# A change to a kernel

A Trainium2 kernel in raw Bass. Each change is traced through the code before it is run; then its result is given, and at the end why.

## The inputs

From the reference program:

~~~python
D_MODEL = 1024
BATCH = 1
SEQ = 256
DEPTH = 2
N_MEM = 256
HEAD_DIM = 64
MIX_WIDTH = D_MODEL
MEM_HEADS = 4
MEM_WIDTH = MEM_HEADS * HEAD_DIM
MAIN_WIDTH = MIX_WIDTH - MEM_WIDTH
SB_HEADS = MAIN_WIDTH // HEAD_DIM
CONV_WIDTH = 3
D_FF = -(-8 * D_MODEL // (3 * 256)) * 256
N_A_LAYERS = DEPTH // 2
N_B_LAYERS = DEPTH - N_A_LAYERS
BLOCK_Q = 128
EPS = 1e-6
CHUNK = 64
N_META = 16
Q_BLOCK = 128
N_MIXERS = 3
NEG_INF = -1e30
REL_BUCKETS = 32
REL_MAX_DIST = 128
REL_HEADS = 16
D_FF_2 = 2816
A_HEADS = 8
A_HD = 64
A_VD = 2 * A_HD
B_HEADS = 16
B_Q_RANK = 256
B_KV_RANK = 256
B_VD = 64
IDX_HEADS = 8
IDX_DIM = 64
TOPK_MAX = 256
C_Q_HEADS = 16
C_KV_HEADS = 2
C_GROUP = C_Q_HEADS // C_KV_HEADS
C_HD = 64
WINDOW = 128
WINDOW_CHUNKS = -(-WINDOW // CHUNK)
C_BEHIND = WINDOW_CHUNKS * CHUNK
_drawn_inputs = setup_inputs
def setup_inputs(seed=0):
    out = dict(first_inputs(seed))
    for name, value in second_inputs(seed + 1).items():
        if name != "x":
            out[name + "_2"] = value
    return out
def setup_inputs(seed=0):
    import zlib
    import numpy as np
    out = dict(_drawn_inputs(seed))
    spreads = {}
    factors = {'kv_norm': 2.742, 'mem_norm': 5.979, 'b_q_norm_2': 8.0}
    for name, (base, spread) in spreads.items():
        noise = np.random.default_rng([zlib.crc32(name.encode()), seed]).standard_normal(out[name].shape)
        drawn = base * np.exp(spread * noise) if base else spread * noise
        out[name] = __import__('jax').numpy.asarray(drawn.astype(out[name].dtype))
    for name, factor in factors.items():
        out[name] = (out[name] * factor).astype(out[name].dtype)
    return out
~~~

## The kernel

This version passes the check below. Parts that the changes do not touch are left out, as marked.

~~~python
from contextlib import ExitStack
import numpy as np
import concourse.bass as bass
from concourse import mybir
F32 = mybir.dt.float32
F32R = mybir.dt.float32r
ACT = mybir.ActivationFunctionType
ALU = mybir.AluOpType
AX = mybir.AxisListType
P = 128
D = 1024
KT = D // P
SEQ = 256
META = 16
TOK = META + SEQ
REAL = slice(META, TOK)
ALL = slice(0, TOK)
F = 2816
FT = F // P
HD = 64
MAIN = 768
MT = MAIN // P
MEM = 256
EPS = 1e-6
HEADS = 16
# ... lines 26 to 33 left out
LOG = KEYS_A + TOK + META
# ... lines 35 to 41 left out
G_MIX, G_KV, G_MEM, G_FFN, G_FINAL, G_FFN1, G_LNMIX, G_FFN2 = 0, 16, 24, 32, 48, 56, 72, 88
G_FIRST = G_FFN
G_CONV, G_LATENT, G_BQ = 104, 122, 126
class Stage:
    def __init__(self, name, count, dmas, size):
        self.name, self.count, self.dmas, self.size, self.first = name, count, dmas, size, None
# ... lines 48 to 51 left out
        for st in stages:
# ... lines 53 to 72 left out
def two_blocks(nc, A, out):
    st, chunks = plan()
    ctx = ExitStack()
    def sb(name, shape, dt=F32, where=ctx):
# ... lines 77 to 79 left out
    with ctx:
# ... lines 81 to 86 left out
        rstd, lnv, ssq, sq = sb("rstd", [P, TOK]), sb("lnv", [P, TOK]), sb("ssq", [P, TOK]), sb("sq", [P, 2, TOK])
        ident, ones, halves, tri = (sb(n, [P, P]) for n in ("ident", "ones", "halves", "tri"))
        eps, gains, small = sb("eps", [P, 1]), sb("gains", [P, P]), sb("small", [P, 4])
        lamb, lprod = sb("lamb", [P, 4, HD]), sb("lprod", [P, 2, HD])
        dots, edots, lam = sb("dots", [P, 2]), sb("edots", [P, 2]), sb("lam", [P, 1])
        vis = sb("vis", [P, LOGB])
        with ExitStack() as one:
# ... lines 94 to 99 left out
            with ExitStack() as ph:
                xin, memin = sb("xin", [P, 2, D], F32, ph), sb("memin", [P, 2, D], F32, ph)
                metain = sb("metain", [META, D], F32, ph)
                vecs, vecs2 = sb("vecs", [P, P], F32, ph), sb("vecs2", [4, P], F32, ph)
# ... lines 104 to 111 left out
        bias = sb("bias", [P, HEADS, LOG])
# ... lines 113 to 140 left out
        bank = ctx.enter_context(nc.psum_tensor("bank", [P, 8, 512], F32))
# ... lines 142 to 144 left out
        head_ready, rest_ready = sem("head_ready"), sem("rest_ready")
        weights_used, drained = sem("weights_used"), sem("drained")
        parts, parts_read = sem("parts"), sem("parts_read")
        x_in, mem_in, meta_in, vec_first, vec_in = (sem(n) for n in ("x_in", "mem_in", "meta_in", "vec_first", "vec_in"))
# ... lines 149 to 151 left out
        vecs_turned, gains_ready, meta_turned = sem("vecs_turned"), sem("gains_ready"), sem("meta_turned")
        turned, x_set = sem("turned"), sem("x_set")
        lam_dots, lam_exp, lam_ready = sem("lam_dots"), sem("lam_exp"), sem("lam_ready")
        sq_ready, ssq_ready, xg_hi_ready, xg_ready = sem("sq_ready"), sem("ssq_ready"), sem("xg_hi_ready"), sem("xg_ready")
        stats_done, ln_done, rstd_ready = sem("stats_done"), sem("ln_done"), sem("rstd_ready")
# ... lines 157 to 175 left out
        xg = (xg_hi, xg_lo)
        prep_cols = [slice(0, MEM)] + [REAL] * 5 + [ALL] * 5 + [REAL]
# ... lines 178 to 182 left out
        PREPS = len(prep_cols)
        xg_first = [KT * sum(bool(t) for t in prep_targets[:e]) for e in range(PREPS + 1)]
        def width(c):
            return c.stop - c.start
        def tile(t, d, c):
            if isinstance(d, int):
                return t[:, d, c]
            return t[:, bass.ds(d, 1), c].rearrange("p a t -> p (a t)")
        def column(t, d):
            return t[:, d:d + 1] if isinstance(d, int) else t[:, bass.ds(d, 1)]
        def across(ap, n):
            return ap.unsqueeze(1).broadcast_to([ap.shape[0], n, ap.shape[1]])
        def landed_at(stage, i, s):
            return chunks.landed[stage.first + s] + 16 * stage.dmas * i
# ... lines 197 to 202 stand in the diff
                self.prep = feeds - 1
                self.hi, self.lo, self.gate, self.up, self.act_cols = hi, lo, gate, up, act_cols
                self.ups, self.downs = st[f"up{n}"], st[f"down{n}"]
                self.acts = FT * n
        one_mem = (act1_hi, act1_lo, gate1, up1, slice(0, SEQ))
        two_mem = (act2_hi, act2_lo, gate2, up2, ALL)
        last_mem = (act2_hi, act2_lo, gate2, up2, slice(0, SEQ))
        ffns = [FeedForward(0, REAL, 3, 1.0, *one_mem), FeedForward(1, REAL, 5, 1.0, *one_mem),
                FeedForward(2, ALL, 7, 0.5, *two_mem), FeedForward(3, ALL, 9, 0.5, *two_mem),
                FeedForward(4, ALL, 10, 0.5, *two_mem), FeedForward(5, REAL, 12, 0.5, *last_mem)]
        order_one = [6, 7, 0, 1, 2, 3, 4, 5]
        outs = [(st["wo0"], 2, REAL, order_one), (st["wo1"], 4, REAL, order_one),
# ... lines 215 to 220 left out
        def _(sp):
# ... lines 222 to 228 left out
            def free(stage, c):
                g = stage.first + c
                if not isinstance(g, int) or g >= 2:
                    sp.wait_ge(rest_ready, g - 1)
            def load(stage, c, s, *sources):
                slot = (stage.first + s) % 2
                free(stage, c)
                for q, src in enumerate(sources):
                    sp.dma_start(part(slot, q), src).then_inc(landed[slot], 16)
# ... lines 238 to 243 stand in the diff
                    load(outs[n][0], c, c % 2, pick(v, 2 * c), pick(v, 2 * c + 1))
            def feed_forward(f, gate, up, down):
                with sp.Fori(0, FT // 2) as i:
                    for s in range(2):
                        load(f.ups, 2 * i + s, s, pick(gate, 2 * i + s), pick(up, 2 * i + s))
                v = tiles(down)
                with sp.Fori(0, KT // 2) as i:
                    for s in range(2):
                        slot = (f.downs.first + s) % 2
# ... lines 253 to 258 stand in the diff
            mixer(st["conv"], (a_in, 0), (a_in, MT), (a_in, 2 * MT))
            out_projection(0, A["w_o"][0])
            feed_forward(ffns[0], tiles(A["w_gate"][0]), tiles(A["w_up"][0]), A["w_down"][0])
            mixer(st["mem1"], (mkv[1], 0), (mkv[1], 2), (b_in, MT))
            mixer(st["stick"], (b_in, 0), (wkv, 0), (wkv, MT))
            out_projection(1, A["w_o"][1])
            feed_forward(ffns[1], tiles(A["w_gate"][1]), tiles(A["w_up"][1]), A["w_down"][1])
            def second_ffn(n, wi, wo):
                feed_forward(ffns[n], tiles(wi, 0, F), tiles(wi, F, 2 * F), wo)
            second_ffn(2, A["ffn1_wi_2"][0], A["ffn1_wo_2"][0])
            aw = tiles(A["a_w_in_2"][0])
# ... lines 270 to 276 left out
            for q in range(2):
                sp.dma_start(part(slot, q), bw[:, :, q * P:(q + 1) * P]).then_inc(landed[slot], 16)
            sp.dma_start(part(slot, 2)[:, :, 0:8], bw[:, :, 576:584]).then_inc(landed[slot], 16)
            sp.dma_start(part(slot, 2)[:, :, 8:P], bw[:, :, 0:P - 8]).then_inc(landed[slot], 16)
            free(win, 1)
            for q in range(2):
                sp.dma_start(part(1 - slot, q), bw[:, :, 256 + q * P:256 + (q + 1) * P]).then_inc(landed[1 - slot], 16)
            for q in range(2):
                sp.dma_start(part(1 - slot, 2)[:, :, q * HD:(q + 1) * HD], bw[:, :, 512:576]).then_inc(landed[1 - slot], 16)
# ... lines 286 to 294 left out
            for t in range(2):
                sp.wait_ge(out_a, t + 1)
                sp.wait_ge(out_v, t + 1)
                sp.dma_start(out[0, t * P:(t + 1) * P, :], ot[:, t, :]).then_inc(stored, 16)
            sp.wait_ge(stored, 32)
        @block.gpsimd
        def _(gp):
# ... lines 302 to 320 left out
            def clear_ssq(e):
                if e:
                    gp.wait_ge(stats_done, e)
                settle(gp.memset(ssq[:, :], 0.0))
            def sum_squares(e, d, s):
# ... lines 326 to 329 left out
                gp.tensor_tensor(ssq[:, c], ssq[:, c], sq[:, s, c], ALU.add).then_inc(ssq_ready, 1)
# ... lines 331 to 340 left out
            gp.dma_start(rbT[:, :], A["rel_bias_2"].rearrange("b h -> h b"), allow_slow_non_contiguous=True).then_inc(rb_in, 16)
# ... lines 342 to 347 left out
            def feed_forward(f):
                with gp.Fori(0, FT // 2) as i:
                    for s in range(2):
                        c = 2 * i + s
                        gate, up = f.gate[:, s, f.act_cols], f.up[:, s, f.act_cols]
                        gp.wait_ge(silu_ready, f.acts + c + 1)
                        gp.wait_ge(drained, f.ups.first + c + 1)
                        gp.tensor_tensor(up, gate, up, ALU.mult).then_inc(act_full, 1)
# ... lines 356 to 362 left out
            gp.wait_ge(weights_used, st["mem1"].first)
# ... lines 364 to 368 left out
            gp.dma_start(skewed.rearrange("q h n -> h q n"), bass.AP(scratch.tensor, 0, [[SPAN, HEADS], [0, P], [1, SPAN]])).then_inc(rows_copied, 16)
            gp.wait_ge(y_ready, 2 * KT)
            gp.memset(bias[:, :, COL_M], 0.0).then_inc(bias_cleared, 1)
            gp.wait_ge(bias_cleared, 1)
            gp.wait_ge(rows_copied, 16)
            for col, q0, rows in ((COL_A, META, P), (COL_B, META + P, P), (COL_M, 0, META)):
                gp.dma_start(bias[0:rows, :, col], bass.AP(skewed.tensor, TOK - 1 - q0,
                             [[HEADS * SPAN - 1, rows], [SPAN, HEADS], [1, width(col)]])).then_inc(bias_in, 16)
# ... lines 377 to 380 left out
            gp.memset(bias[0:HD, :, KEYS_A + TOK - HD:KEYS_A + TOK], NEG).then_inc(bias_ready, 1)
# ... lines 382 to 386 left out
            gp.wait_ge(weights_used, st["win"].first + 1)
            for r in range(2):
                gp.dma_start(uv[:, r, :, :], A["b_w_uv_2"][0][:, r * P:(r + 1) * P, :].rearrange("h p n -> p h n")).then_inc(uv_in, 16)
# ... lines 390 to 401 left out
        def _(act):
# ... lines 403 to 407 left out
            def tables(name):
                act.preload_act_table_set(name)
            def split(stage, pair, s):
                g, slot = stage.first + 2 * pair + s, (stage.first + s) % 2
                act.wait_ge(landed[slot], landed_at(stage, pair, s))
                if not isinstance(g, int) or g >= 2:
                    act.wait_ge(weights_used, g - 1)
                act.activation(w_hi[slot][:, 0:stage.size], raw[slot][:, 0:stage.size], ACT.Copy).then_inc(head_ready, 1)
            def split_ahead(g):
                if g + 2 < len(chunks.at):
                    split(*place(g + 2))
            def prepare(e, d, s, src):
                n = KT * e + d
                if not isinstance(n, int) or n >= 2:
                    act.wait_ge(ssq_ready, n - 1)
                act.activation(sq[:, s, prep_cols[e]], src, ACT.Square).then_inc(sq_ready, 1)
                for t, (hi, _, gain, c) in enumerate(prep_targets[e]):
                    ins = act.activation(tile(hi, d, c), src, ACT.Copy, scale=column(gains, gain + d))
                    if t == len(prep_targets[e]) - 1:
# ... lines 427 to 467 stand in the diff
            act.activation(edots[:, :], dots[:, :], ACT.Exp).then_inc(lam_exp, 1)
            def values_turned(n):
                act.wait_ge(v_turned, n + 1)
                act.activation(vn[:, :, :], bank[:, 6, 0:2 * P].rearrange("p (a b) -> p a b", b=P), ACT.Copy).then_inc(v_ready, 1)
            def mem_chain(u):
                act.wait_ge(m_max, u + 1)
                for q in range(4):
                    ins = act.activation(pm[:, q, :], bank[:, 4 + q // 2, (q % 2) * MEM:(q % 2 + 1) * MEM], ACT.Exp,
                                         bias=nm1[:, q:q + 1], accum_out=sm1[:, q:q + 1])
                ins.then_inc(m_exp, 1)
                values_turned(attends("mem", u))
                act.wait_ge(m_turned, u + 1)
                act.activation(ptm[:, :, :], bank[:, 6:8, :], ACT.Copy).then_inc(m_pt, 1)
            def stick_chain(u):
# ... lines 482 to 484 left out
                act.activation(sl[:, :, :], sl[:, :, :], ACT.Ln, bias=ones[:, 0:1]).then_inc(s_log, 1)
# ... lines 486 to 488 left out
            def pair_end(n, d):
                act.wait_ge(o_done, n + 1)
                act.activation(y_hi[:, d, REAL], bank[:, 3, 0:SEQ], ACT.Copy).then_inc(y_hi_ready, 1)
            def first_mixers(layer):
                m = st[f"mem{layer}"]
                for c in range(2 + MT):
# ... lines 495 to 501 left out
                    else:
                        act.wait_ge(y_full, c - 1)
                        act.activation(y_hi[:, c - 2, REAL], cy[:, c % 2, :], ACT.Copy).then_inc(y_hi_ready, 1)
            def diff_mixer():
                first = st["diff"].first
                for i in range(10):
                    h, b = i - 1, i - 2
                    if 0 <= h < 8:
# ... lines 510 to 512 left out
                        act.activation(aln[:, :, :], aln[:, :, :], ACT.Exp, scale=-0.5).then_inc(a_rms, 1)
                    if b >= 0:
                        act.wait_ge(a_turned, b + 1)
                        act.activation(apt[:, :], bank[:, 3, 0:384], ACT.Copy)
                        act.activation(apt0[:, :], bank[0:META, 4, 0:TOK], ACT.Copy).then_inc(a_pt, 1)
                        act.wait_ge(a_o, b + 1)
                        act.activation(osq[:, :], bank[:, 5, 0:TOK], ACT.Square).then_inc(a_osq, 1)
                    if 0 <= h < 8:
                        act.wait_ge(a_vt, h + 1)
                        act.activation(avn[0:META, 0, :], bank[0:META, 4, 0:P], ACT.Copy)
                        act.activation(avn[:, 1:3, :], bank[:, 4, P:3 * P].rearrange("p (a b) -> p a b", b=P), ACT.Copy).then_inc(a_v, 1)
# ... lines 524 to 528 left out
                    if b >= 0:
                        act.wait_ge(a_osum, b + 1)
                        settle(act.activation(oln[:, :], bank[:, 3, 0:TOK], ACT.Ln, bias=eps[:, 0:1], scale=1.0 / P))
                        act.activation(oln[:, :], oln[:, :], ACT.Exp, scale=-0.5).then_inc(a_orms, 1)
                    if i < 8:
                        act.wait_ge(parts_read, 2 * mixer_order(st["diff"], i) + 2)
                        act.activation(asq[:, :, :], aqkv[:, i % 2, 0:2, :], ACT.Square).then_inc(a_sq, 1)
                    if b >= 0:
                        act.wait_ge(a_oy, b + 1)
                        act.activation(y_hi[:, b, :], oy[:, :], ACT.Copy).then_inc(y_hi_ready, 1)
            def index():
                win, uqi = st["win"].first, st["uqi"].first
                act.wait_ge(drained, win + 1)
# ... lines 542 to 545 left out
                act.activation(rcq[:, 0:SEQ], rcq[:, 0:SEQ], ACT.Exp, scale=-0.5).then_inc(i_rcq, 1)
                act.wait_ge(i_cq, 1)
                act.activation(cq_hi[:, :, :], cq[:, :, :], ACT.Copy).then_inc(i_cq_hi, 1)
                act.wait_ge(drained, win + 2)
# ... lines 550 to 555 left out
                act.activation(rck[:, :], rck[:, :], ACT.Exp, scale=-0.5).then_inc(i_rms, 1)
                split_ahead(win + 1)
                split_ahead(uqi)
                for h in range(8):
# ... lines 560 to 562 left out
                    act.activation(rel[:, h % 2, :], bank[:, (5, 6, 7, 0)[h % 4], 0:LOGB], ACT.Relu, scale=HD ** -0.5).then_inc(i_rel, 1)
                n = 0
                for t, keys in enumerate(KEY_TILES):
                    for half in range(2):
                        act.wait_ge(i_vb, n + 1)
                        k = width(keys)
                        act.activation(vb[0:k, t, half * 512:(half + 1) * 512], bank[0:k, 1 + half, :], ACT.Copy).then_inc(i_vb_out, 1)
                        n += 1
            def pick_mixer():
                index()
                first = st["uq"].first
                for i in range(10):
                    c, b = i - 1, i - 2
                    if 0 <= c < 8:
                        act.wait_ge(b_sums, c + 1)
                        settle(act.activation(lq[:, :], bank[:, 2, 0:4], ACT.Ln, bias=eps[:, 0:1], scale=1.0 / 256))
                        act.activation(rq[:, :], lq[:, :], ACT.Exp, scale=-0.5).then_inc(b_rq, 1)
                    if b >= 0:
                        act.wait_ge(b_turned, b + 1)
                        act.activation(bpt[:, :, :], bank[:, 5:7, 0:384], ACT.Copy)
                        act.activation(bpt0[:, :, :], bank[0:META, 7, :].rearrange("p (e q) -> p e q", e=2), ACT.Copy).then_inc(b_pt, 1)
# ... lines 584 to 590 left out
                    if i < 8:
                        act.wait_ge(drained, first + i + 1)
                        act.activation(qs[:, :, :], qa[:, :, :], ACT.Square).then_inc(b_sq, 1)
                    if b >= 0:
                        act.wait_ge(b_o, b + 1)
                        act.activation(y_hi[:, b, REAL], bank[:, 2, HD:HD + SEQ], ACT.Copy).then_inc(y_hi_ready, 1)
                    if i < 8:
                        split_ahead(first + i)
            def out_projection(n):
                stage, e, c, _ = outs[n]
                for d in range(KT):
                    act.wait_ge(drained, stage.first + d // 2 + 1)
# ... lines 603 to 605 left out
            def feed_forward(f):
                ups, downs = f.ups, f.downs
                inverse_rms(f.prep)
                tables("silu_and_others")
                def up(c, s, stage, pair, parity):
                    split(stage, pair, parity)
                    act.wait_ge(gate_ready, f.acts + c + 1)
                    gate = f.gate[:, s, f.act_cols]
                    act.activation(gate, gate, ACT.Silu).then_inc(silu_ready, 1)
                    act.wait_ge(act_full, f.acts + c + 1)
                    act.activation(tile(f.hi, c, f.act_cols), f.up[:, s, f.act_cols], ACT.Copy).then_inc(act_hi_ready, 1)
                with act.Fori(0, FT // 2 - 1) as i:
                    for s in range(2):
# ... lines 619 to 624 stand in the diff
                        prepare(f.feeds, d, s, tile(x, d, f.cols))
                with act.Fori(0, KT // 2 - 1) as i:
# ... lines 627 to 635 stand in the diff
            inverse_rms(3)
            first_mixers(1)
            out_projection(1)
# ... lines 639 to 646 stand in the diff
            out_projection(2)
            feed_forward(ffns[3])
            feed_forward(ffns[4])
            inverse_rms(10)
            pick_mixer()
            out_projection(3)
            feed_forward(ffns[5])
            for t in range(2):
                act.wait_ge(out_turned, t + 1)
                act.activation(ot[:, t, 0:512], bank[:, 2 * t, :], ACT.Copy).then_inc(out_a, 1)
        @block.vector
        def _(v):
# ... lines 659 to 662 left out
                v.wait_ge(v_step, steps[0])
            def split(stage, pair, s):
                g, slot, n = stage.first + 2 * pair + s, (stage.first + s) % 2, stage.size
                v.wait_ge(head_ready, g + 1)
                v.tensor_tensor(w_lo[slot][:, 0:n], raw[slot][:, 0:n], w_hi[slot][:, 0:n].bitcast(F32), ALU.subtract).then_inc(rest_ready, 1)
            def split_ahead(g):
                if g + 2 < len(chunks.at):
                    split(*place(g + 2))
            def prepare(e, d, s, src):
                if prep_targets[e]:
                    v.wait_ge(xg_hi_ready, xg_first[e] + d + 1)
                for t, (hi, lo, gain, cols) in enumerate(prep_targets[e]):
                    ins = v.scalar_tensor_tensor(out=tile(lo, d, cols), in0=src, scalar=column(gains, gain + d),
                                                 in1=tile(hi, d, cols).bitcast(F32), op0=ALU.mult, op1=ALU.subtract)
# ... lines 677 to 693 stand in the diff
            settle(v.tensor_copy(small[:, 0:3], bank[:, 6, P:P + 3]))
            v.tensor_scalar(small[:, 0:1], small[:, 0:1], 0.8, None, ALU.mult)
            v.tensor_scalar(small[:, 1:2], small[:, 1:2], HD ** -0.5, None, ALU.mult).then_inc(gains_ready, 1)
            v.wait_ge(meta_turned, 1)
            v.tensor_copy(x[:, :, 0:META], bank[:, 5, 0:KT * META].rearrange("p (d m) -> p d m", m=META))
            v.tensor_tensor(lprod[:, 0, :], lamb[:, 0, :], lamb[:, 1, :], ALU.mult)
            settle(v.tensor_tensor(lprod[:, 1, :], lamb[:, 2, :], lamb[:, 3, :], ALU.mult))
# ... lines 701 to 704 left out
            def take(stage, u, p, to, src, factor, scale=None):
                if p < 2:
                    v.wait_ge(parts, 2 * mixer_order(stage, u) + p + 1)
                else:
                    v.wait_ge(weights_used, stage.first + u + 1)
# ... lines 710 to 713 left out
                ins.then_inc(parts_read if p < 2 else drained, 1)
            def mem_chain(u, take):
                v.wait_ge(m_scores, u + 1)
                v.tensor_reduce(nm1[:, :], bank[:, 4:6, :].rearrange("p e (t m) -> p (e t) m", m=MEM), AX.X, ALU.max, negate=True).then_inc(m_max, 1)
# ... lines 718 to 740 left out
            def pair_end(y_n, d):
                v.wait_ge(y_hi_ready, y_n + 1)
                v.tensor_tensor(y_lo[:, d, REAL], bank[:, 3, 0:SEQ], y_hi[:, d, REAL].bitcast(F32), ALU.subtract).then_inc(y_ready, 1)
# ... lines 744 to 752 left out
            def first_mixers(layer, e):
                m, main = st[f"mem{layer}"], st["stick" if layer else "conv"]
                y0 = KT * layer
                v.wait_ge(rstd_ready, e + 1)
                if not layer:
                    v.memset(cu[:, :, 0:2], 0.0)
                def take_part(u, p):
                    if u < 2:
                        factor, scale = (rstd_m[:, :], None) if p < 2 else (rstd[:, REAL], HD ** -0.5)
# ... lines 762 to 766 left out
                for c in range(2 + MT):
# ... lines 768 to 778 left out
                    else:
                        v.wait_ge(drained, m.first + c + 1)
# ... lines 781 to 785 left out
                        v.tensor_tensor(y_lo[:, c - 2, REAL], cy[:, c % 2, :], y_hi[:, c - 2, REAL].bitcast(F32), ALU.subtract).then_inc(y_ready, 1)
                        next_part(2)
            def diff_mixer():
                stage = st["diff"]
                tiles = tuple(enumerate((COL_A, COL_B, COL_M)))
                v.wait_ge(rstd_ready, 8)
# ... lines 792 to 831 left out
            def index():
# ... lines 833 to 857 left out
                v.wait_ge(weights_used, uqi + 1)
                v.tensor_copy(qi[:, :, :], bank[:, 3:5, :].rearrange("p a (b q) -> p (a b) q", q=SEQ)).then_inc(drained, 1)
# ... lines 860 to 889 left out
            def read_queries(c):
                v.wait_ge(weights_used, st["uq"].first + c + 1)
                v.tensor_copy(qa[:, :, :], bank[:, 0:2, :].rearrange("p a (b q) -> p (a b) q", q=SEQ)).then_inc(drained, 1)
# ... lines 893 to 928 left out
            def out_projection(n):
                stage, e, c, _ = outs[n]
                for i in range(4):
                    v.wait_ge(weights_used, stage.first + i + 1)
                    add_to_x(2 * i, 2 * (i % 2), c, 1.0)
                    add_to_x(2 * i + 1, 2 * (i % 2) + 1, c, 1.0).then_inc(drained, 1)
# ... lines 935 to 937 left out
            def feed_forward(f):
                ups, downs, e = f.ups, f.downs, f.feeds
                n = width(f.cols)
                v.wait_ge(rstd_ready, f.prep + 1)
                if f.acts:
                    v.wait_ge(act_ready, f.acts)
                def up(c, s, first, stage, pair):
                    v.wait_ge(weights_used, ups.first + c + 1)
                    if not first:
                        v.wait_ge(act_ready, f.acts + c - 1)
                    v.tensor_tensor(f.gate[:, s, f.act_cols], bank[:, 2 * s, 0:n], rstd[:, f.cols], ALU.mult).then_inc(gate_ready, 1)
                    v.tensor_tensor(f.up[:, s, f.act_cols], bank[:, 2 * s + 1, 0:n], rstd[:, f.cols], ALU.mult).then_inc(drained, 1)
                    split(stage, pair, s)
                for s in range(2):
                    up(s, s, True, ups, 1)
                with v.Fori(1, FT // 2 - 1) as i:
                    for s in range(2):
                        up(2 * i + s, s, False, ups, i + 1)
                for s in range(2):
                    up(FT - 2 + s, s, False, downs, 0)
                def down(d, s):
                    v.wait_ge(weights_used, downs.first + d + 1)
                    add_to_x(d, 4 + s, f.cols, f.scale).then_inc(drained, 1)
                    if e < PREPS:
                        prepare(e, d, s, tile(x, d, f.cols))
                with v.Fori(0, KT // 2 - 1) as i:
# ... lines 964 to 972 stand in the diff
            feed_forward(ffns[0])
            first_mixers(1, 3)
            out_projection(1)
            feed_forward(ffns[1])
            v.wait_ge(rstd_ready, 6)
            for d in range(KT):
                v.scalar_tensor_tensor(out=x[:, d, REAL], in0=x[:, d, REAL], scalar=gains[:, G_FINAL + d:G_FINAL + d + 1],
                                       in1=rstd[:, REAL], op0=ALU.mult, op1=ALU.mult).then_inc(x_set, 1)
# ... lines 981 to 986 stand in the diff
            feed_forward(ffns[3])
            feed_forward(ffns[4])
            pick_mixer()
            out_projection(3)
            feed_forward(ffns[5])
            for t in range(2):
                v.wait_ge(out_turned, t + 1)
                v.tensor_copy(ot[:, t, 512:D], bank[:, 2 * t + 1, :]).then_inc(out_v, 1)
        @block.tensor
        def _(pe):
            mm = pe.matmul
            def product(to, slot, at, moving, cols, order=range(KT), before=None, start=True, stop=True):
                hi, lo = moving
                for i, k in enumerate(order):
                    if before:
                        before(i, k)
                    w = slice(at + k * P, at + (k + 1) * P)
                    mm(to, lhsT=w_hi[slot][:, w], rhs=hi[:, k, cols], start=start and i == 0, stop=False)
                    mm(to, lhsT=w_hi[slot][:, w], rhs=lo[:, k, cols], start=False, stop=False)
                    ins = mm(to, lhsT=w_lo[slot][:, w], rhs=hi[:, k, cols], start=False, stop=stop and i == len(order) - 1)
                return ins
            def operand(e):
                return lambda i, k: pe.wait_ge(xg_ready, xg_first[e] + i + 1)
            def stats(e):
                c = prep_cols[e]
# ... lines 1012 to 1040 stand in the diff
                for d in range(KT):
                    ins = turn(bank[:, 5, d * META:(d + 1) * META], metain[:, d * P:(d + 1) * P], META)
                ins.then_inc(meta_turned, 1)
            def half(e):
                return slice(HD * e, HD * (e + 1))
            def turn_values(g, q):
                pe.wait_ge(drained, g + 1)
                for t in range(2):
                    ins = turn(bank[:, 6, t * P:(t + 1) * P], qkv[:, q, 2, t * P:(t + 1) * P])
                ins.then_inc(v_turned, 1)
            def mem_steps(u, g, q, mixer, y_n):
                def scores():
                    pe.wait_ge(drained, g + 1)
# ... lines 1054 to 1058 left out
                def turn_probs():
                    pe.wait_ge(m_probs, u + 1)
                    pe.wait_ge(v_ready, attends("mem", u) + 1)
# ... lines 1062 to 1102 left out
            def mixer_part(stage, u, p, moving, cols, before=None):
                g, n = stage.first + u, mixer_order(stage, u)
                if p == 0:
                    pe.wait_ge(rest_ready, g + 1)
                if p == 2 or n in (0, 8, 16):
                    if g:
                        pe.wait_ge(drained, g)
                else:
                    pe.wait_ge(parts_read, 2 * n - 1 + p)
                product(bank[:, p, 0:width(cols)], g % 2, p * KT * P, moving, cols, before=before).then_inc(parts if p < 2 else weights_used, 1)
            def first_mixers(layer, e):
# ... lines 1114 to 1116 left out
                for u in range(3 + MT):
                    g, n = m.first + u, KT * layer + u
                    for p in range(3):
                        if steps[p] and p == 0:
                            steps[0]()
                        if n == 0 and p == 2:
                            other_inputs()
                        if u < 2:
                            mixer_part(m, u, p, *(mems if p < 2 else own), before=operand(e) if u == 0 and p == 2 else None)
                        elif u < 2 + MT:
# ... lines 1127 to 1133 stand in the diff
                    if u < 2:
                        steps = mem_steps(2 * layer + u, g, u % 2, mixer_order(m, u), n)
                    else:
                        steps = stick_steps(u - 2, g, u % 2, mixer_order(main, u - 2), n) if layer and u < 2 + MT else [None] * 4
            def diff_steps(h):
                q = h % 2
                def sums():
                    pe.wait_ge(a_sq, h + 1)
# ... lines 1142 to 1146 left out
                def turn_values():
                    pe.wait_ge(drained, st["diff"].first + h + 1)
# ... lines 1149 to 1171 left out
                def outputs():
# ... lines 1173 to 1177 left out
                    mm(bank[:, 5, META + P:TOK], lhsT=avn[:, 2, :], rhs=apt[:, SEQ:384], start=False, stop=True).then_inc(a_o, 1)
                def out_sums():
                    pe.wait_ge(a_osq, h + 1)
                    mm(bank[:, 3, 0:TOK], lhsT=ones[:, :], rhs=osq[:, :], start=True, stop=True).then_inc(a_osum, 1)
# ... lines 1182 to 1203 left out
            def index():
                win, uqi = st["win"].first, st["uqi"].first
                pe.wait_ge(rest_ready, win + 1)
                pe.wait_ge(drained, win)
# ... lines 1208 to 1211 left out
                ins.then_inc(weights_used, 1)
                pe.wait_ge(rest_ready, win + 2)
# ... lines 1214 to 1220 left out
                ins.then_inc(weights_used, 1)
# ... lines 1222 to 1229 left out
                pe.wait_ge(rest_ready, uqi + 1)
                pe.wait_ge(i_cq_ready, 1)
                latent_product(uqi, 3).then_inc(weights_used, 1)
                pe.wait_ge(i_kid, 1)
                pe.wait_ge(drained, uqi + 1)
# ... lines 1235 to 1302 left out
            def pick_mixer():
                index()
                stage, steps = st["uq"], [pick_steps(c) for c in range(8)]
                for i in range(10):
# ... lines 1307 to 1309 left out
                    if i < 8:
                        pe.wait_ge(rest_ready, g + 1)
                        pe.wait_ge(drained, g)
# ... lines 1313 to 1322 left out
                    if i < 8:
                        latent_product(g, 0, (2, 3)).then_inc(weights_used, 1)
                    if outputs:
                        outputs()
            def out_piece(n, i, q, order, before=None, **flags):
                stage, _, cols, _ = outs[n]
# ... lines 1329 to 1332 left out
            def early(n, p):
                i, q = p // 2, p % 2
                pe.wait_ge(rest_ready, outs[n][0].first + i + 1)
                pe.wait_ge(drained, outs[n][0].first)
                out_piece(n, i, q, outs[n][3][:EARLY], y_there(n), stop=False)
            def out_projection(n, begun):
                stage, _, _, order = outs[n]
                for i in range(4):
                    g = stage.first + i
                    pe.wait_ge(rest_ready, g + 1)
                    pe.wait_ge(drained, max(g - 1, stage.first))
                    for q in range(2):
                        if 2 * i + q < begun:
                            ins = out_piece(n, i, q, order[EARLY:], y_there(n, EARLY), start=False)
                        else:
                            ins = out_piece(n, i, q, order, y_there(n) if i == 0 else None)
# ... lines 1349 to 1377 stand in the diff
                def acts_there(i, k):
                    if k in (0, FT - 2):
                        pe.wait_ge(act_ready, f.acts + (FT if k else FT - 2))
                with pe.Fori(0, KT // 2) as i:
                    for s in range(2):
                        pe.wait_ge(rest_ready, downs.first + 2 * i + s + 1)
# ... lines 1384 to 1390 stand in the diff
            first_mixers(1, 3)
            out_projection(1, 3)
            feed_forward(ffns[1])
            stats(5)
            feed_forward(ffns[2])
            diff_mixer()
            out_projection(2, 3)
            feed_forward(ffns[3])
            feed_forward(ffns[4])
# ... lines 1400 to 1402 left out
            for t in range(2):
                for d in range(KT):
                    if t == 0:
                        pe.wait_ge(drained, ffns[5].downs.first + d + 1)
                    ins = turn(bank[:, 2 * t + d // 4, (d % 4) * P:(d % 4 + 1) * P], x[:, d, META + t * P:META + (t + 1) * P])
                ins.then_inc(out_turned, 1)
NAMES = ("x", "mem", "mix_norm", "a_in", "conv_w", "b_in", "kv_norm", "w_kv_shared", "w_mem_kv", "w_o", "ffn_norm", "w_gate",
# ... lines 1410 to 1412 left out
def kernel(**inputs):
# ... lines 1414 to 1417 left out
    A = {n: nc.dram_tensor(f"in_{n}", arrays[f"in_{n}"].shape, F32, kind="ExternalInput").ap() for n in NAMES}
# ... lines 1419 to 1421 left out
~~~

## The check

Each version is built for the chip and then run in the instruction-level simulator with its race detector on. The run must end, and the outputs must be finite and agree with the reference within bounds. A version can fail by a data race, a semaphore race, a deadlock, NaN or inf, wrong values, a read of memory that it has not written, or a refusal by the build. The simulator fills memory that was never written with NaN and refuses most reads of bytes that still belong to an earlier tile.

## Change 1, to the kernel above

~~~diff
--- before.py
+++ after.py
@@ -197,6 +197,12 @@
         def place(g):
             stage, i = chunks.at[g]
             return stage, i // 2, i % 2
+        def rows_of(w):
+            return w.rearrange({1: "(t p) -> t p", 2: "l (t p) -> (l t) p"}[len(w.shape)], p=P)
+        def input_tile(n):
+            return bank[:, n // 2, (n % 2) * SEQ:(n % 2 + 1) * SEQ]
+        def stats_bank(e):
+            return bank[:, 7 if e else 0, 0:width(prep_cols[e])]
         class FeedForward:
             def __init__(self, n, cols, feeds, scale, hi, lo, gate, up, act_cols):
                 self.n, self.cols, self.feeds, self.scale = n, cols, feeds, scale
@@ -238,6 +244,8 @@
             def mixer(stage, *columns):
                 for c in range(stage.count):
                     load(stage, c, c % 2, *(pick(v, j + c) for v, j in columns))
+                    if stage is st["mem0"]:
+                        (x_input if c == 0 else other_vectors)()
             def out_projection(n, w):
                 v = tiles(w)
                 for c in range(4):
@@ -253,6 +261,20 @@
                         free(f.downs, 2 * i + s)
                         sp.dma_start(raw[slot][:, 0:F].rearrange("p (k n) -> p k n", n=P),
                                      pick(v, 2 * i + s)).then_inc(landed[slot], 16)
+            def x_input():
+                sp.dma_start(xin[:, :, :], A["x"][0].rearrange("(t p) n -> p t n", p=P)).then_inc(x_in, 16)
+            def other_vectors():
+                for w, r in ((A["ffn_norm"], G_FFN), (A["final_norm"], G_FINAL), (A["ln_ffn1_2"], G_FFN1), (A["ln_mix_2"], G_LNMIX),
+                             (A["ln_ffn2_2"], G_FFN2), (A["conv_w"][0], G_CONV), (A["b_latent_norm_2"][0], G_LATENT), (A["b_q_norm_2"][0], G_BQ)):
+                    src = rows_of(w)
+                    sp.dma_start(vecs[r:r + src.shape[0], :], src).then_inc(vec_in, 16)
+                sp.dma_start(vecs2[0:1, :], A["a_subln_2"]).then_inc(vec_in, 16)
+                for r in range(2):
+                    for half in range(2):
+                        sp.dma_start(vecs2[1 + r:2 + r, half * HD:(half + 1) * HD], A["a_qk_norm_2"][0, r:r + 1, :]).then_inc(vec_in, 16)
+                sp.dma_start(metain[:, :], A["meta_tokens_2"]).then_inc(meta_in, 16)
+                sp.dma_start(lamb[:, :, :], bass.AP(A["a_lambda_2"].tensor, A["a_lambda_2"].offset, [[0, P], [HD, 4], [1, HD]])).then_inc(vec_in, 16)
+            sp.dma_start(memin[:, :, :], A["mem"][0].rearrange("(t p) n -> p t n", p=P)).then_inc(mem_in, 16)
             a_in, b_in, wkv = tiles(A["a_in"][0]), tiles(A["b_in"][0]), tiles(A["w_kv_shared"])
             mkv = [tiles(A["w_mem_kv"][l]) for l in range(2)]
             mixer(st["mem0"], (mkv[0], 0), (mkv[0], 2), (a_in, 3 * MT))
@@ -427,41 +449,27 @@
                         ins.then_inc(xg_hi_ready, 1)
             def inverse_rms(e):
                 c = prep_cols[e]
-                tables("natural_log_exp_and_others")
                 act.wait_ge(stats_done, e + 1)
-                act.activation(lnv[:, c], bank[:, 7, 0:width(c)], ACT.Ln, bias=eps[:, 0:1], scale=1.0 / D).then_inc(ln_done, 1)
+                act.activation(lnv[:, c], stats_bank(e), ACT.Ln, bias=eps[:, 0:1], scale=1.0 / D).then_inc(ln_done, 1)
                 act.wait_ge(ln_done, e + 1)
                 act.activation(rstd_m[:, c] if e == 0 else rstd[:, c], lnv[:, c], ACT.Exp, scale=-0.5).then_inc(rstd_ready, 1)
             def y_head(n, d, c, src):
                 act.activation(y_hi[:, d, c], src, ACT.Copy).then_inc(y_hi_ready, 1)
-            def vector(w, r, done):
-                src = w.rearrange({1: "(t p) -> t p", 2: "l (t p) -> (l t) p"}[len(w.shape)], p=P)
-                act.dma_start(vecs[r:r + src.shape[0], :], src).then_inc(done, 16)
-            act.dma_start(memin[:, :, :], A["mem"][0].rearrange("(t p) n -> p t n", p=P)).then_inc(mem_in, 16)
-            vector(A["mix_norm"], G_MIX, vec_first)
-            vector(A["kv_norm"], G_KV, vec_first)
-            vector(A["mem_norm"], G_MEM, vec_first)
-            act.dma_start(xin[:, :, :], A["x"][0].rearrange("(t p) n -> p t n", p=P)).then_inc(x_in, 16)
-            for w, r in ((A["ffn_norm"], G_FFN), (A["final_norm"], G_FINAL), (A["ln_ffn1_2"], G_FFN1), (A["ln_mix_2"], G_LNMIX),
-                         (A["ln_ffn2_2"], G_FFN2), (A["conv_w"][0], G_CONV), (A["b_latent_norm_2"][0], G_LATENT), (A["b_q_norm_2"][0], G_BQ)):
-                vector(w, r, vec_in)
-            act.dma_start(vecs2[0:1, :], A["a_subln_2"]).then_inc(vec_in, 16)
-            for r in range(2):
-                for half in range(2):
-                    act.dma_start(vecs2[1 + r:2 + r, half * HD:(half + 1) * HD], A["a_qk_norm_2"][0, r:r + 1, :]).then_inc(vec_in, 16)
-            act.dma_start(metain[:, :], A["meta_tokens_2"]).then_inc(meta_in, 16)
-            act.dma_start(lamb[:, :, :], bass.AP(A["a_lambda_2"].tensor, A["a_lambda_2"].offset, [[0, P], [HD, 4], [1, HD]])).then_inc(vec_in, 16)
+            for w, r in ((A["mix_norm"], G_MIX), (A["kv_norm"], G_KV), (A["mem_norm"], G_MEM)):
+                src = rows_of(w)
+                act.dma_start(vecs[r:r + src.shape[0], :], src).then_inc(vec_first, 16)
             tables("natural_log_exp_and_others")
             act.wait_ge(gains_ready, 1)
             act.wait_ge(consts, 1)
             for d in range(KT):
-                act.wait_ge(turned, d + 1)
-                prepare(0, d, d % 2, bank[:, d % 4, 0:MEM])
+                act.wait_ge(turned, d // 2 + 1)
+                prepare(0, d, d % 2, input_tile(d))
             split(*place(0))
+            inverse_rms(0)
             for d in range(KT):
-                act.wait_ge(x_set, d + 1)
-                prepare(1, d, d % 2, x[:, d, REAL])
-            inverse_rms(0)
+                act.wait_ge(turned, (KT + d) // 2 + 1)
+                act.activation(x[:, d, REAL], input_tile(KT + d), ACT.Copy)
+                prepare(1, d, d % 2, input_tile(KT + d))
             split(*place(1))
             inverse_rms(1)
             act.wait_ge(lam_dots, 1)
@@ -619,6 +627,7 @@
                         up(2 * i + s, s, ups, i + 1, s)
                 for s in range(2):
                     up(FT - 2 + s, s, downs, 0, s)
+                tables("natural_log_exp_and_others")
                 def down(d, s):
                     act.wait_ge(drained, downs.first + d + 1)
                     if f.feeds < PREPS:
@@ -627,9 +636,11 @@
                     for s in range(2):
                         down(2 * i + s, s)
                         split(downs, i + 1, s)
-                for d in (KT - 2, KT - 1):
-                    down(d, d % 2)
-                    split_ahead(downs.first + d)
+                down(KT - 2, 0)
+                split_ahead(downs.first + KT - 2)
+                down(KT - 1, 1)
+                if f.n != 1:
+                    split_ahead(downs.first + KT - 1)
             first_mixers(0)
             out_projection(0)
             feed_forward(ffns[0])
@@ -639,8 +650,9 @@
             feed_forward(ffns[1])
             inverse_rms(5)
             for d in range(KT):
-                act.wait_ge(x_set, KT + d + 1)
+                act.wait_ge(x_set, d + 1)
                 prepare(6, d, d % 2, x[:, d, ALL])
+            split_ahead(ffns[1].downs.first + KT - 1)
             feed_forward(ffns[2])
             inverse_rms(7)
             diff_mixer()
@@ -677,17 +689,13 @@
                     if t == len(prep_targets[e]) - 1:
                         ins.then_inc(xg_ready, 1)
             v.wait_ge(vecs_turned, 1)
-            v.tensor_copy(gains[:, 0:G_FIRST], bank[:, 6, 0:G_FIRST]).then_inc(gains_ready, 1)
+            v.tensor_copy(gains[:, 0:G_FIRST], bank[:, 7, 0:G_FIRST]).then_inc(gains_ready, 1)
             v.wait_ge(gains_ready, 1)
             for d in range(KT):
-                prepare(0, d, d % 2, bank[:, d % 4, 0:MEM])
+                prepare(0, d, d % 2, input_tile(d))
             split(*place(0))
             for d in range(KT):
-                v.wait_ge(turned, KT + d + 1)
-                v.tensor_copy(x[:, d, REAL], bank[:, d % 4, 0:SEQ]).then_inc(x_set, 1)
-                if d > 0:
-                    prepare(1, d - 1, (d - 1) % 2, x[:, d - 1, REAL])
-            prepare(1, KT - 1, 1, x[:, KT - 1, REAL])
+                prepare(1, d, d % 2, input_tile(KT + d))
             split(*place(1))
             v.wait_ge(vecs_turned, 2)
             v.tensor_copy(gains[:, G_FIRST:P], bank[:, 6, G_FIRST:P])
@@ -964,9 +972,11 @@
                     for s in range(2):
                         down(2 * i + s, s)
                         split(downs, i + 1, s)
-                for d in (KT - 2, KT - 1):
-                    down(d, d % 2)
-                    split_ahead(downs.first + d)
+                down(KT - 2, 0)
+                split_ahead(downs.first + KT - 2)
+                down(KT - 1, 1)
+                if f.n != 1:
+                    split_ahead(downs.first + KT - 1)
             first_mixers(0, 1)
             out_projection(0)
             v.wait_ge(rows_stored, 16)
@@ -981,6 +991,7 @@
                 if d > 0:
                     prepare(6, d - 1, (d - 1) % 2, x[:, d - 1, ALL])
             prepare(6, KT - 1, 1, x[:, KT - 1, ALL])
+            split_ahead(ffns[1].downs.first + KT - 1)
             feed_forward(ffns[2])
             diff_mixer()
             out_projection(2)
@@ -1012,29 +1023,31 @@
                 pe.wait_ge(ssq_ready, KT * (e + 1))
                 if e:
                     pe.wait_ge(rstd_ready, e)
-                mm(bank[:, 7, 0:width(c)], lhsT=ones[:, :], rhs=ssq[:, c], start=True, stop=True).then_inc(stats_done, 1)
+                mm(stats_bank(e), lhsT=ones[:, :], rhs=ssq[:, c], start=True, stop=True).then_inc(stats_done, 1)
             def turn(to, src, rows=P):
                 return pe.transpose(out=to, in_=src, identity=ident[0:rows, 0:rows])
             pe.wait_ge(ident_ready, 1)
             pe.wait_ge(vec_first, 48)
-            turn(bank[:, 6, 0:G_FIRST], vecs[0:G_FIRST, :], G_FIRST).then_inc(vecs_turned, 1)
-            pe.wait_ge(mem_in, 16)
+            turn(bank[:, 7, 0:G_FIRST], vecs[0:G_FIRST, :], G_FIRST).then_inc(vecs_turned, 1)
             for n in range(2 * KT):
                 d, src = n % KT, (memin, xin)[n // KT]
-                if n == KT:
-                    pe.wait_ge(x_in, 16)
-                if n == KT + 4:
+                if d == 0:
+                    pe.wait_ge((mem_in, x_in)[n // KT], 16)
+                if n == 2 * KT - 2:
+                    pe.wait_ge(gains_ready, 1)
+                for t in range(2):
+                    ins = turn(input_tile(n)[:, t * P:(t + 1) * P], src[:, t, d * P:(d + 1) * P])
+                if n % 2:
+                    ins.then_inc(turned, 1)
+                if n == KT - 1:
                     pe.wait_ge(consts, 1)
+                    pe.wait_ge(xg_ready, 2)
                     stats(0)
-                if 4 <= n < KT + 4:
-                    pe.wait_ge(xg_ready, n - 3)
-                elif n >= KT + 4:
-                    pe.wait_ge(x_set, n - KT - 3)
-                turn(bank[:, d % 4, 0:P], src[:, 0, d * P:(d + 1) * P])
-                turn(bank[:, d % 4, P:2 * P], src[:, 1, d * P:(d + 1) * P]).then_inc(turned, 1)
+            pe.wait_ge(rstd_ready, 1)
+            pe.wait_ge(xg_ready, KT)
             def other_inputs():
                 pe.wait_ge(vec_in, 16 * 14)
-                pe.wait_ge(gains_ready, 1)
+                pe.wait_ge(xg_ready, 2 * KT)
                 turn(bank[:, 6, 0:P], vecs[:, :])
                 turn(bank[:, 6, P:P + 3], vecs2[0:3, :], 3).then_inc(vecs_turned, 1)
                 pe.wait_ge(meta_in, 16)
@@ -1127,7 +1140,7 @@
                             mixer_part(main, u - 2, p, *(shared if p and layer else own))
                         elif layer:
                             early(1, p)
-                        if u == 0 and p == 2:
+                        if u == 0 and p == (0 if layer else 2):
                             stats(e)
                         if steps[p + 1]:
                             steps[p + 1]()
@@ -1349,29 +1362,21 @@
                     ins.then_inc(weights_used, 1)
             def feed_forward(f):
                 ups, downs, n = f.ups, f.downs, width(f.cols)
-                def up(c, s, before=None):
+                def up(c, s):
                     pe.wait_ge(rest_ready, ups.first + c + 1)
                     pe.wait_ge(drained, ups.first + c - 1)
                     for q in range(2):
-                        ins = product(bank[:, 2 * s + q, 0:n], (ups.first + s) % 2, q * KT * P, xg, f.cols,
-                                      before=before if q == 0 else None)
+                        ins = product(bank[:, 2 * s + q, 0:n], (ups.first + s) % 2, q * KT * P, xg, f.cols)
                     ins.then_inc(weights_used, 1)
-                if f.prep == 6:
-                    pe.wait_ge(rest_ready, ups.first + 2)
-                    pe.wait_ge(drained, ups.first)
-                    for k in range(KT):
-                        pe.wait_ge(xg_ready, xg_first[f.prep] + k + 1)
-                        for s in range(2):
-                            for q in range(2):
-                                ins = product(bank[:, 2 * s + q, 0:n], (ups.first + s) % 2, q * KT * P, xg, f.cols, [k],
-                                              start=k == 0, stop=k == KT - 1)
-                            if k == KT - 1:
-                                ins.then_inc(weights_used, 1)
-                    stats(f.prep)
-                else:
-                    up(0, 0, operand(f.prep))
-                    stats(f.prep)
-                    up(1, 1)
+                pe.wait_ge(rest_ready, ups.first + 1)
+                pe.wait_ge(drained, ups.first)
+                for k in range(KT):
+                    pe.wait_ge(xg_ready, xg_first[f.prep] + k + 1)
+                    for q in range(2):
+                        ins = product(bank[:, q, 0:n], ups.first % 2, q * KT * P, xg, f.cols, [k], start=k == 0, stop=k == KT - 1)
+                ins.then_inc(weights_used, 1)
+                stats(f.prep)
+                up(1, 1)
                 with pe.Fori(1, FT // 2) as i:
                     for s in range(2):
                         up(2 * i + s, s)
@@ -1384,7 +1389,6 @@
                         pe.wait_ge(drained, downs.first + 2 * i + s - 1)
                         product(bank[:, 4 + s, 0:n], (downs.first + s) % 2, 0, (f.hi, f.lo), f.act_cols, range(FT),
                                 acts_there).then_inc(weights_used, 1)
-            pe.wait_ge(x_set, KT)
             first_mixers(0, 1)
             out_projection(0, 0)
             feed_forward(ffns[0])
~~~

### Trace

1. Hunks in order.
- Helpers: `input_tile(n)` is bank n//2, half n%2. `stats_bank(e)` is bank 0 for e=0, otherwise bank 7.
- SP `mixer`: `x_input` after chunk 0 of mem0, `other_vectors` after later chunks.
- SP takes over the loads of `xin`, `vecs[32:]`, `vecs2`, `metain`, `lamb` and `memin` (`x_in`, `vec_in`, `meta_in`, `mem_in`).
- ACT: `inverse_rms` loses its table load. Prep 0 and prep 1 read banks 0-7 under `turned`. ACT now writes `x[:, d, REAL]`. `inverse_rms(0)` moves earlier.
- ACT `feed_forward`: table load before the downs; the last split is deferred for n=1; the `x_set` wait becomes `d + 1`.
- DVE: gains come from bank 7; the `x` copy, its `turned` wait and its `x_set` increments are removed; the same deferred split.
- PE: 16 input tiles in banks 0-7, `turned` once per bank, `stats(0)` into bank 0, new waits on `xg_ready`, `gains_ready`, `rstd_ready`.
- PE: `stats(e)` moves to p=0 for layer 1; the first up chunk is interleaved by k; `pe.wait_ge(x_set, KT)` is removed.

2. SP loads. `mem_steps` runs for `u < 2`, so mem0 has two chunks and `other_vectors` runs once. It adds 8+1+4+1 = 14 DMAs on `vec_in`, matching `16 * 14`. With `first` 0 and c in 0,1, `free` does not wait, so these issue at once. The closures are defined before the `mixer(st["mem0"]...)` call. Every wait is for the full count, which the Trainium skill page "DMA: Bandwidth & Descriptors" gives as the only value meaning that all data landed.

3. `turned`. It is incremented at n = 1, 3, ..., 15, giving 1..8, after bank n//2 is complete. ACT prep 0 waits d//2+1: d=0,1 need 1 (bank 0), d=7 needs 4 (bank 3). Prep 1: d=0 needs 5 (bank 4), d=7 needs 15//2+1 = 8 (bank 7). PE never writes a bank while it is released to readers.

4. Do ACT and DVE meet in one bank? DVE `prepare(0, 0)` waits `xg_hi_ready >= 1` and reads `bank[:, 0, 0:256]`. ACT, with `turned >= 1` already met and no `ssq_ready` wait for n=1, goes straight to `prepare(0, 1)` and reads `bank[:, 0, 256:512]`. Nothing orders ACT's d=1 reads against DVE's d=0 read. Both are reads of disjoint columns on all 128 partitions of bank 0. The Trainium skill page "PSUM — Partial Sum Buffer" states that two different engines on one bank and quadrant at once collide, read against read and disjoint columns included. Before the change tile d lived in bank d%4, so neighbours d and d+1 were in different banks. The same pair repeats for (d=2,3), (4,5), (6,7) and in banks 4-7 for prep 1. Whether `prep_targets[0]` is non-empty is in left-out lines, but PE's `wait_ge(xg_ready, 2)` inside prep 0 needs it to be, so the DVE reads occur.

5. A further overlap within the same tile: ACT raises `xg_hi_ready` on its last target copy, so DVE's read of tile d follows all ACT reads of tile d. That part closes; only the neighbouring half stays open.

6. Bank 0 reuse by `stats(0)`. PE waits `xg_ready >= 2` (DVE read tiles 0 and 1, and through `xg_hi_ready` ACT's copies did too) and `ssq_ready >= 8` (all squares summed). Bank 0 is free of readers. ACT's Ln waits `stats_done >= 1`. PE's next write to bank 0 follows `pe.wait_ge(rstd_ready, 1)`; banks 1-3 follow `pe.wait_ge(xg_ready, KT)`. Closed.

7. Deadlock at `stats(0)`? It is issued after n=7, with `turned` = 4, enough for all of prep 0. ACT then runs `split(0)` (needs only the landing) and `inverse_rms(0)`, which PE satisfies. PE goes on to n=8..15 without waiting on `rstd_ready`. No cycle.

8. Bank 7. The gains transpose writes columns 0:32; DVE copies them and raises `gains_ready` to 1; PE waits for it at n=14 before writing tile 14. `stats(1)` writes bank 7 after `mixer_part(p=2)`, which follows `other_inputs` and its `wait_ge(xg_ready, 2 * KT)`, so all readers of tiles 14 and 15 are done. The transposes into banks 6 and 5 sit behind the same wait. `rstd_ready >= 1` is met.

9. Cycle through `other_inputs`? `xg_ready` = 16 needs DVE `split(0)` (head_ready 1) and prep 1 (`xg_hi_ready` 9..16 from ACT, after `turned` 8). PE parts p=0,1 need `rest_ready >= 1`, raised before prep 1. `parts_read` for p=1 is 2·0−1+1 = 0. All satisfiable. `ssq` clearing waits `stats_done >= 1`, met earlier than before; the Pool body is left out.

10. New writer of `x`. ACT's `x[:, d, REAL]` copy carries no increment. The next ACT instructions, Square and Copy, do. DVE's first use of `x` in `add_to_x` comes after its wait on `xg_hi_ready` for d, raised by a later ACT instruction on a strict FIFO queue. ACT's own reread of `x` in `out_projection` follows `drained`, raised by DVE after that chain. DVE writes only `x[:, :, 0:META]` meanwhile, disjoint bytes. ACT reading PSUM into fp32 SBUF is legal. Closed by the `xg_hi_ready` wait.

11. `x_set`. The only increments left are the 8 in the final norm, so values 1..8 match ACT's `d + 1`. Nothing waits above 8.

12. Deferred split for n=1. Let g = downs.first+7; the split is of g+2, the second up chunk of ffns[2]. ACT runs it after prep 6, waiting `weights_used >= g+1`, long met. PE's first chunk needs `rest_ready >= ups.first + 1` = g+2, raised by the split of g+1, not deferred. `stats(6)` follows, then `up(1, 1)` needs g+3, raised by DVE after prep 6. `head_ready` and `rest_ready` still rise in g order, since no other split lies between. No cycle.

13. First up chunk. k=0 starts bank 0 and bank 1 with `start=True`; separate banks, so neither group clears the other's bits. `drained >= ups.first` is stronger than the old `first - 1`, and depends on earlier PE work and DVE's drain. `weights_used` rises once, then once in `up(1, 1)`.

14. `stats(e)` at p=0 of layer 1 (e=3) waits `ssq_ready >= 32` and `rstd_ready >= 3`, both from ffns[0]. ACT's `inverse_rms(3)` precedes `first_mixers(1)`. Bank 7's last reader was the Ln of e=2. Closed.

15. Tables. The set is loaded at the start and after each Silu run, so every later Ln has it unless left-out lines switch sets.

16. Weighing. Counts, write-after-read orders and values close on printed lines. The one open item is step 4: ACT reading `input_tile(1)` unordered against DVE reading `input_tile(0)` in bank 0, present on the first trip of prep 0 with no wait between them. It is the first and only fault found. The doubt is whether the detector flags a read-read pair on disjoint columns; the skill counts it as a collision. The forecast is a PSUM bank conflict.

Verdict before the run: it fails with a data race (chance of passing: 42 in 100).

### Result

The version failed with a data race.

~~~text
PsumBankConflict: PSUM bank conflict (core 0): DVE READ(bank) and the earlier Activation READ(bank) both use PSUM bank 0, partitions 0-31, and nothing orders them: the earlier instruction is Activation instruction #7 and engine DVE is only synchronized with Activation instructions through #5.
Prior Instruction I-1308 : ACT Activation out=[dt.float32r@mg_hi_set+256:[[2048, 128], [1, 256]]] in=[dt.float32@bank_set+256:[[4096, 128], [1, 256]], 0, dt.float32@gains_set+25:[[128, 128], [1, 1]], 0] func=ActivationFunctionType.Copy  update:S[xg_hi_ready]++1
Current Instruction I-3173 : DVE TensorScalarPtr wait:S[xg_hi_ready]>=1 out=[dt.float32r@mg_lo_set:[[2048, 128], [1, 256]]] in=[dt.float32@bank_set:[[4096, 128], [1, 256]], dt.float32@gains_set+24:[[128, 128], [1, 1]], dt.float32@mg_hi_set:[[2048, 128], [1, 256]]] op0=AluOpType.mult reverse0=False op1=AluOpType.subtract reverse1=False apply_transpose=False is_tensor_scalar_addr=False is_scalar_tensor_tensor=True is_tensor_tensor_scan=False negate_second_output=False  update:S[xg_ready]++1
~~~

## Trying a fix

Step 4 found it: Activation #7 is the `xg_hi_ready` copy of tile 1 at `bank_set+256`; DVE reads tile 0 after `xg_hi_ready>=1`, synchronized only through #5. DVE must wait for each pair's second copy, in prep 0 and prep 1, keeping the eight-bank layout.

~~~diff
--- before.py
+++ after.py
@@ -693,7 +693,9 @@
             v.wait_ge(gains_ready, 1)
             for d in range(KT):
+                v.wait_ge(xg_hi_ready, xg_first[0] + d // 2 * 2 + 2)
                 prepare(0, d, d % 2, input_tile(d))
             split(*place(0))
             for d in range(KT):
+                v.wait_ge(xg_hi_ready, xg_first[1] + d // 2 * 2 + 2)
                 prepare(1, d, d % 2, input_tile(KT + d))
             split(*place(1))
~~~

DVE now enters a bank only after ACT has finished both tiles there, and ACT's next tile lies in another bank. The waits reach 8 and 16, exactly the increments of the two preps. ACT's printed waits inside a prep need PE and Pool, not DVE, so no cycle appears. PE's waits on `xg_ready` still protect banks 0 to 7. The remaining risk is a later fault, such as input buffers reused under left-out lines. Chance of passing: 80 in 100.

The patched version passed the check.

The run confirms that ordering DVE behind ACT's last read in each pair clears the check; the patched version was not run on a chip. It cures the fault without extra order: an odd tile's wait is as before. DVE's work on an even tile no longer overlaps ACT's on its neighbour. The forecast's "not DVE" holds for the direct waits only: PE's `pe.wait_ge(xg_ready, 2)` before tiles 8 to 15 needs DVE, which needs only prep 0.

## Why change 1 failed

The rule comes from the Trainium skill page "PSUM — Partial Sum Buffer": two engines on one bank and quadrant at once collide, read against read and on disjoint columns too. The earlier kernel had the same wait, protected by `bank[:, d % 4, 0:MEM]`, which put neighbouring tiles in different banks. On a chip, an overlap raises status 1004 and readers can get wrong data, by that page; not run.

The trace in hindsight. Step 4 decided it and named the reported pair. One detail is false: with step 9's own n = 0, `mixer_part` takes the branch `if p == 2 or n in (0, 8, 16)`, so for g = 0 it issues no `parts_read` wait at all; that nothing blocks there still holds. The result settles step 16's doubt: the detector does flag a read-read pair on disjoint columns. It also confirms step 4's inference that `prep_targets[0]` is non-empty, since the DVE instruction writes `mg_lo_set`. Steps 2 (mem0's chunk count, inferred from `u < 2`), 9 (the Pool body) and 15 (table sets) rested on left-out lines; the patched version differs only in DVE's waits, so none of them failed the check; whether the simulator would notice a wrong table set is not shown. The repeats that step 4 named in the other banks, prep 1's included, are covered by the patch's two waits; their failure was not run.

To carry over. When a change packs two tiles into one PSUM bank that ScalarE and VectorE both read in a pipeline, check that the second engine's wait covers the first engine's last read of the whole bank, not only of its own tile.
